# A change to a kernel

A Trainium2 kernel in raw Bass. Each change is traced through the code before it is run; then its result is given, and at the end why.

## The inputs

From the reference program:

~~~python
D_MODEL = 1024
BATCH = 1
SEQ = 512
DEPTH = 2
DEC_BATCH = 8
DEC_SEQ = 16
PAST_LEN = 128
CHUNK = 64
N_EVEN = (DEPTH + 1) // 2
N_ODD = DEPTH // 2
N_HEADS = 8
N_KV_HEADS = 2
Q_PER_KV = N_HEADS // N_KV_HEADS
HEAD_DIM = 64
ATTN_WIDTH = N_HEADS * HEAD_DIM
KV_WIDTH = N_KV_HEADS * HEAD_DIM
WINDOW = 128
WINDOW_CHUNKS = WINDOW // CHUNK
N_BUCKETS = 32
MAX_DISTANCE = 128
CONV_WIDTH = D_MODEL // 2
CONV_K = 3
IN_WIDTH = ATTN_WIDTH + 2 * KV_WIDTH + 3 * CONV_WIDTH
MIX_WIDTH = ATTN_WIDTH + CONV_WIDTH
SPLIT_POINTS = (ATTN_WIDTH, ATTN_WIDTH + KV_WIDTH, ATTN_WIDTH + 2 * KV_WIDTH,
                ATTN_WIDTH + 2 * KV_WIDTH + CONV_WIDTH, ATTN_WIDTH + 2 * KV_WIDTH + 2 * CONV_WIDTH)
POOL_SIZES = (2, 4, 8, 16)
POOL_GROUPS = len(POOL_SIZES)
POOL_GROUP = D_MODEL // POOL_GROUPS
POOL_MAX = max(POOL_SIZES)
D_FF = 2816
EPS = 1e-6
NEG = -1e30
kernel_name = "hybrid_streaming_encoder_step"
_drawn_inputs = setup_inputs
def setup_inputs(seed: int = 0) -> dict:
    key = jax.random.key(seed)
    ks = jax.random.split(key, 20)
    f32 = jnp.float32
    def nrm(k, shape, s):
        return s * jax.random.normal(k, shape, f32)
    lc = min(WINDOW, PAST_LEN)
    return {
        "x_prompt": nrm(ks[0], (BATCH, SEQ, D_MODEL), 1.0),
        "x_sample": nrm(ks[1], (DEC_BATCH, DEC_SEQ, D_MODEL), 1.0),
        "cache_attn_k": nrm(ks[2], (N_EVEN, DEC_BATCH, lc, N_KV_HEADS, HEAD_DIM), 1.0),
        "cache_attn_v": nrm(ks[3], (N_EVEN, DEC_BATCH, lc, N_KV_HEADS, HEAD_DIM), 1.0),
        "cache_conv": nrm(ks[4], (N_EVEN, DEC_BATCH, CONV_K - 1, CONV_WIDTH), 1.0),
        "cache_pool": nrm(ks[5], (N_ODD, DEC_BATCH, POOL_MAX - 1, D_MODEL), 1.0),
        "norm_g": 1.0 + nrm(ks[6], (DEPTH, 3, D_MODEL), 0.05),
        "ffn_w_gate": nrm(ks[7], (DEPTH, 2, D_MODEL, D_FF), D_MODEL ** -0.5),
        "ffn_w_up": nrm(ks[8], (DEPTH, 2, D_MODEL, D_FF), D_MODEL ** -0.5),
        "ffn_w_down": nrm(ks[9], (DEPTH, 2, D_FF, D_MODEL), D_FF ** -0.5),
        "mix_w_in": nrm(ks[10], (N_EVEN, D_MODEL, IN_WIDTH), D_MODEL ** -0.5),
        "mix_w_out": nrm(ks[11], (N_EVEN, MIX_WIDTH, D_MODEL), MIX_WIDTH ** -0.5),
        "conv_w": nrm(ks[12], (N_EVEN, CONV_K, CONV_WIDTH), CONV_K ** -0.5),
        "attn_sinks": nrm(ks[13], (N_EVEN, N_HEADS), 0.5),
        "rel_bias_table": nrm(ks[14], (N_BUCKETS, N_HEADS), 0.5),
        "pool_w": nrm(ks[15], (N_ODD, POOL_GROUPS, POOL_GROUP, POOL_GROUP), POOL_GROUP ** -0.5),
        "pool_scale": 1.0 + nrm(ks[16], (N_ODD, D_MODEL), 0.1),
        "final_norm_g": 1.0 + nrm(ks[17], (D_MODEL,), 0.05),
    }
def setup_inputs(seed=0):
    import zlib
    import numpy as np
    out = dict(_drawn_inputs(seed))
    spreads = {}
    factors = {'attn_sinks': 35.656, 'rel_bias_table': 2.917}
    for name, (base, spread) in spreads.items():
        noise = np.random.default_rng([zlib.crc32(name.encode()), seed]).standard_normal(out[name].shape)
        drawn = base * np.exp(spread * noise) if base else spread * noise
        out[name] = __import__('jax').numpy.asarray(drawn.astype(out[name].dtype))
    for name, factor in factors.items():
        out[name] = (out[name] * factor).astype(out[name].dtype)
    return out
~~~

## The kernel

This version passes the check below. Parts that the changes do not touch are left out, as marked.

~~~python
from contextlib import ExitStack
import numpy as np
import concourse.bass as bass
from concourse import mybir
F32 = mybir.dt.float32
F32R = mybir.dt.float32r
ACT = mybir.ActivationFunctionType
ALU = mybir.AluOpType
AX = mybir.AxisListType
P = 128
D_MODEL, D_FF = 1024, 2816
SEQ, STREAMS, T_NEW = 512, 8, 16
TOKENS = SEQ + STREAMS * T_NEW
# ... lines 14 to 20 stand in the diff
EPS = 1e-6
# ... lines 22 to 27 stand in the diff
IN_CHUNK = {"ffn0": 0, "mix": 22, "ffn1": 31, "ffn2": 53, "pool": 75, "ffn3": 76}
IN_CHUNKS = 98
IN_UNIT = {"ffn0": 0, "mix": 44, "ffn1": 62, "ffn2": 106, "ffn3": 150}
OUT_UNIT = {"ffn0": 0, "mix": 48, "ffn1": 64, "ffn2": 112, "pool": 160, "ffn3": 176}
OUT_CHUNK = {"ffn0": 0, "mix": 24, "ffn1": 32, "ffn2": 56, "ffn3": 80}
# ... lines 33 to 38 stand in the diff
PAIRED = [(a, h) for i in range(4) for h in (0, 1) for a in (2 * i, 2 * i + 1)]
HALVES = [(a, h) for h in (0, 1) for a in range(8)]
MIX_UNITS = [(0, 0), (0, 1)] + [(2 * i + 1 + a, h) for i in range(4) for h in (0, 1) for a in (0, 1)]
ATTN_UNITS = NCHUNK + STREAMS // 2
# ... lines 43 to 48 stand in the diff
def steps(eng, n, body, peel_first=False, peel_last=False):
    lo, hi = int(peel_first), n - int(peel_last)
    if peel_first:
        body(0)
    if hi - lo == 1:
        body(lo)
    elif hi > lo:
        with eng.Fori(lo, hi) as i:
            body(i)
    if peel_last:
        body(n - 1)
def bucket_one_hot():
    out = np.zeros((NBUCKETS, LINE), np.float32)
    for i in range(LINE - 1):
# ... lines 63 to 66 left out
        else:
            b = 8
            while b < 15 and n * n >= 64 * 2 ** (b - 7):
# ... lines 70 to 84 stand in the diff
        def sbuf(name, shape, dt=F32):
            return keep(nc.sbuf_tensor(name, shape, dt))
        def over(name, shape, at, dt=F32):
            return nc.alloc_sbuf_tensor_at(name, shape, dt, offset=at)
        base = -(-nc.sbuf_base // 32) * 32
        a_hi = sbuf("a_hi", [P, 8, TOKENS], F32R)
        a_lo = sbuf("a_lo", [P, 8, TOKENS], F32R)
        out_hi = sbuf("out_hi", [P, 2, 8, P], F32R)
        out_lo = sbuf("out_lo", [P, 2, 8, P], F32R)
        A_HI, A_LO = base, base + 8 * TOKENS * 4
# ... lines 95 to 98 left out
        in_hi = sbuf("in_hi", [P, 2, 2, 8, P], F32R)
# ... lines 100 to 102 left out
        ss = sbuf("ss", [P, 2, HALF])
        rstd = sbuf("rstd", [P, 2, HALF])
        t1 = sbuf("t1", [P, 2, HALF])
        t2 = sbuf("t2", [P, 2, HALF])
        mean_w = sbuf("mean_w", [P, P])
        ident = sbuf("ident", [P, P])
        eps = sbuf("eps", [P, 8])
# ... lines 110 to 115 stand in the diff
        vs_nat = over("vs_nat", [T_NEW, STREAMS, P], arena + 4096)
        ck_t = over("ck_t", [P, STREAMS, P], arena + 8192)
# ... lines 118 to 132 left out
        kv_rows = over("kv_rows", [P, 3, P], A_HI + 18080)
        ck_nat = over("ck_nat", [P, STREAMS, P], A_LO + 12800)
# ... lines 135 to 155 stand in the diff
        in_landed = [sem(f"in_landed{i}") for i in range(2)]
        out_landed = [sem(f"out_landed{i}") for i in range(2)]
        start_landed = [sem(f"x_landed{i}") for i in range(5)]
        vec_landed, const_landed, line_stored, bias_landed = sem("vec_landed"), sem("const_landed"), sem("line_stored"), sem("bias_landed")
        cache_landed, pool_landed = sem("cache_landed"), sem("pool_landed")
        stored = sem("stored")
        in_hi_done, in_split = sem("in_hi_done"), sem("in_split")
        out_hi_done, out_split = sem("out_hi_done"), sem("out_split")
        in_mm, in_read = sem("in_mm"), sem("in_read")
        gate_scaled, silu_done, hidden_done, hidden_hi, hidden_lo = (
            sem("gate_scaled"), sem("silu_done"), sem("hidden_done"), sem("hidden_hi"), sem("hidden_lo"))
        out_mm, x_updated = sem("out_mm"), sem("x_updated")
        sq_done, ss_done, xg_hi_done, xg_lo_done = sem("sq_done"), sem("ss_done"), sem("xg_hi_done"), sem("xg_lo_done")
        rms_done = sem("rms_done")
        mean_mm, rstd_done, ss_cleared = sem("mean_mm"), sem("rstd_done"), sem("ss_cleared")
        pool_ready, dve_ready = sem("pool_ready"), sem("dve_ready")
# ... lines 172 to 178 stand in the diff
        cache_copied = sem("cache_copied")
        u_cleared, tap0_done, conv_done = sem("u_cleared"), sem("tap0_done"), sem("conv_done")
        branch_done, branch_hi, branch_lo = sem("branch_done"), sem("branch_hi"), sem("branch_lo")
        tail_turned, tail_copied = sem("tail_turned"), sem("tail_copied")
        scores_mm, scores_biased, max_done, exp_done = sem("scores_mm"), sem("scores_biased"), sem("max_done"), sem("exp_done")
# ... lines 184 to 196 stand in the diff
            return t1[:, i]
        def attn_views(t, a):
            if t < NCHUNK:
                dst = a[:, 0:4, t * CHUNK:(t + 1) * CHUNK].rearrange("p (a g) q -> p a g q", a=2)
                src = psum[:, 4:6, 384:512].rearrange("p a (g q) -> p a g q", g=2)
            else:
                s = 2 * (t - NCHUNK)
                dst = a[:, 0:4, SEQ + s * T_NEW:SEQ + (s + 2) * T_NEW].rearrange("p j (s t) -> p s j t", s=2)
                src = psum[:, 4:6, 384:448].rearrange("p s (j t) -> p s j t", j=4)
            return dst, src
        def conv_views(j, half, tap):
            if half == 0:
# ... lines 209 to 216 stand in the diff
            def in_free(n):
                wait(sp, in_split, 2 * n - 2)
# ... lines 219 to 258 left out
            def load_pool():
                n = IN_CHUNK["pool"]
                in_free(n)
                for t in range(2):
                    src = pool_w[0, 2 * t:2 * t + 2].rearrange("g (k p) c -> p (g k) c", p=P)
                    dst = in_raw[:, n % 2, t].rearrange("p (q m) c -> p q (m c)", m=2)
                    sp.dma_start(dst, src).then_inc(in_landed[n % 2], 16)
# ... lines 266 to 272 stand in the diff
                    steps(sp, 3, lambda i: load_ffn_out(phase, layer, which, g, 2 + 2 * i))
                    if g < 2:
# ... lines 275 to 299 left out
            load_ffn("ffn1", 0, 1, start_ffn_in("ffn2", 1, 0), start_ffn_out("ffn2", 1, 0))
            load_ffn("ffn2", 1, 0, pool_then_ffn3, start_ffn_out("ffn3", 1, 1))
# ... lines 302 to 315 stand in the diff
                pe.matmul(dst, w_hi, v_hi, start=first, stop=False)
                pe.matmul(dst, w_hi, v_lo, start=False, stop=False)
                return pe.matmul(dst, w_lo, v_hi, start=False, stop=last)
# ... lines 319 to 324 stand in the diff
                for t in range(2):
                    if t and between:
# ... lines 327 to 331 left out
            def xg_ready(m, half):
                wait(pe, xg_lo_done, 16 * SPLIT_NORM[m] + (16 if half else first_half_count(m)))
            def out_unit(phase, c, d, group_k, v, half, ready):
# ... lines 335 to 341 left out
                last.then_inc(out_mm, 1)
            def ffn(phase, index):
                m = NORM[phase]
                for g, gk in enumerate(GROUPS):
                    f0 = sum(GROUPS[:g])
                    def in_body(i, peeled):
                        n = IN_CHUNK[phase] + f0 + 2 * i
                        u = IN_UNIT[phase] + 2 * f0 + 4 * i
                        for q, (j, half) in enumerate(((0, 0), (1, 0), (0, 1), (1, 1))):
# ... lines 351 to 356 stand in the diff
                        with pe.Fori(1, gk // 2) as i:
# ... lines 358 to 360 left out
                    hidden = 44 * index + 2 * (f0 + gk)
                    def out_body(i):
# ... lines 363 to 370 stand in the diff
            for half in range(2):
                for s, (tile, lo, hi) in enumerate(((0, 0, 128), (1, 0, 128), (2, 0, 64)) if half == 0 else ((2, 64, 128), (3, 0, 128), (4, 0, 128))):
                    pe.wait_ge(start_landed[tile], 16)
                for d in range(KT):
                    i = half * 8 + d
                    wait(pe, x_ready, i - 3)
                    at = 0
# ... lines 378 to 493 left out
            for p, (d, half) in enumerate(PAIRED):
                if p in (0, 2):
                    pe.wait_ge(branch_lo, 6 + 2 * half)
                    pe.wait_ge(attn_lo, ATTN_UNITS)
# ... lines 498 to 546 stand in the diff
                for t in range(2):
                    act.activation(in_hi[:, slot, t], in_raw[:, slot, t], ACT.Copy).then_inc(in_hi_done, 1)
            def out_hi_split(d, landed, k, used):
                wait(act, out_landed[d % 2], landed)
                wait(act, out_mm, used)
                act.activation(out_hi[:, d % 2, 0:k], out_raw[:, d % 2, 0:k], ACT.Copy).then_inc(out_hi_done, 1)
            def toward_norm(m, p, d, half, v):
                if v is not None:
                    act.wait_ge(x_updated, v + 1)
                wait(act, ss_done, 16 * m + p - 1)
                act.activation(sq(p % 2), x[:, d, cols(half)], ACT.Square).then_inc(sq_done, 1)
                if m in SPLIT_NORM:
                    act.activation(xg_hi[:, d, cols(half)], x[:, d, cols(half)], ACT.Copy,
                                   scale=vec[:, bass.ds(8 * m + d, 1)]).then_inc(xg_hi_done, 1)
            def ffn(phase, index):
                after = AFTER[phase]
                for g, gk in enumerate(GROUPS):
# ... lines 564 to 583 left out
                    elif end:
                        steps(act, gk // 2 - 1, in_body)
                        in_body(gk // 2 - 1, False)
# ... lines 587 to 595 stand in the diff
                                j = q - 2
                                if isinstance(i, int) and i == 3 and g == 2:
# ... lines 598 to 608 stand in the diff
                if tile == 0:
# ... lines 610 to 614 left out
            act.activation(vec[:, :], psum[:, 7, 0:V_ROWS], ACT.Copy).then_inc(vec_ready, 1)
            act.wait_ge(vec_ready, 1)
            def start_tile(i):
                half, d = i // 8, i % 8
                act.wait_ge(x_turned, i + 1)
                act.activation(x[:, d, cols(half)], psum[:, i % 4, 0:HALF], ACT.Copy).then_inc(x_ready, 1)
# ... lines 621 to 624 left out
            in_hi_split(0, 0, 0, False)
# ... lines 626 to 633 stand in the diff
            ffn("ffn0", 0)
# ... lines 635 to 719 left out
            act.activation(conv_rows[:, :], psum[0:18, 7, :], ACT.Copy).then_inc(tail_copied, 1)
            for p, (d, half) in enumerate(PAIRED):
                toward_norm(NORM["ffn1"], p, d, half, OUT_UNIT["mix"] + p)
                if half:
                    if d < 6:
# ... lines 725 to 762 stand in the diff
                for t in range(2):
                    wait(dve, in_hi_done, split + t + 1)
                    dve.tensor_tensor(in_lo[:, slot, t], in_raw[:, slot, t], in_hi[:, slot, t].bitcast(F32), ALU.subtract).then_inc(in_split, 1)
            def out_lo_split(slot, c, k):
                wait(dve, out_hi_done, c + 1)
                dve.tensor_tensor(out_lo[:, slot, 0:k], out_raw[:, slot, 0:k], out_hi[:, slot, 0:k].bitcast(F32), ALU.subtract).then_inc(out_split, 1)
            def toward_norm(m, p, d, half):
                wait(dve, sq_done, 16 * m + p + 1)
# ... lines 771 to 776 stand in the diff
                    dve.scalar_tensor_tensor(xg_lo[:, d, cols(half)], x[:, d, cols(half)], vec[:, bass.ds(8 * m + d, 1)],
                                             xg_hi[:, d, cols(half)].bitcast(F32), ALU.mult, ALU.subtract).then_inc(xg_lo_done, 1)
            def update_x(v, d, half, bank, scale):
                wait(dve, out_mm, v + 1)
# ... lines 781 to 790 stand in the diff
                for g, gk in enumerate(GROUPS):
# ... lines 792 to 818 left out
                    elif phase == "ffn3" and g == 2:
                        steps(dve, gk // 2 - 1, in_body)
# ... lines 821 to 842 stand in the diff
            dve.memset(ss[:, 1], 0.0).then_inc(ss_cleared, 1)
            dve.memset(stats[:], 0.0).then_inc(dve_ready, 1)
            dve.wait_ge(vec_ready, 1)
            for i in range(16):
                toward_norm(0, i, i % 8, i // 8)
# ... lines 848 to 855 stand in the diff
            def bias_scores(t):
# ... lines 857 to 978 left out
            for p, (d, half) in enumerate(PAIRED):
# ... lines 980 to 1050 stand in the diff
            pool.wait_ge(ident_cleared, 1)
            pool.affine_select(out=ident[:], in_=ident[:], compare_op=ALU.not_equal, fill=1.0, base=0,
# ... lines 1053 to 1079 left out
            for t in range(ATTN_UNITS):
                n = min(t + 1, 3) * CHUNK if t < NCHUNK else PAST + T_NEW
                pool.wait_ge(inv_done, t + 1)
                for q in range(4 if t < NCHUNK else 2):
                    rows = probs[:, q // 2, q % 2, 1:1 + n]
                    last = pool.tensor_scalar(rows, rows, stats[:, 2, q:q + 1], None, ALU.mult)
                last.then_inc(probs_done, 1)
# ... lines 1087 to 1128 stand in the diff
OUTPUTS = [(1, SEQ, D_MODEL), (STREAMS, T_NEW, D_MODEL), (1, 1, WINDOW, 2, HD), (1, 1, WINDOW, 2, HD), (1, 1, 2, 512),
# ... lines 1130 to 1140 left out
    for i, shape in enumerate(OUTPUTS):
# ... lines 1142 to 1145 left out
~~~

## The check

Each version is built for the chip and then run in the instruction-level simulator with its race detector on. The run must end, and the outputs must be finite and agree with the reference within bounds. A version can fail by a data race, a semaphore race, a deadlock, NaN or inf, wrong values, a read of memory that it has not written, or a refusal by the build. The simulator fills memory that was never written with NaN and refuses most reads of bytes that still belong to an earlier tile. The race detector takes semaphore waits and drains, with what follows from them, as order. Queue order serves between TensorE's matmuls and transposes, except in the row-tile case below; on another engine it does not order a compute instruction's write after an earlier compute instruction's read, whatever the distance. It also counts as data races, when nothing orders them, two engines on one PSUM bank and 32-partition quadrant, reads included; two matmuls from different row tiles of one tiling mode into one bank and quadrant; and two Pool instructions in which different Q7 cores both read or both write the same 16 partitions, the cores being counted from each operand's start partition. A wait on an engine's compute instruction covers its earlier compute instructions. Most reads of SBUF or PSUM bytes last written under another tensor's name are refused, padding included.

## Change 1, to the kernel above

~~~diff
--- before.py
+++ after.py
@@ -14,7 +14,7 @@
 HALF = TOKENS // 2
 KT = D_MODEL // P
 FT = D_FF // P
-GROUPS = (8, 8, 6)
+GROUPS = (6, 8, 8)
 CHUNK, WINDOW, HD = 64, 128, 64
 NCHUNK = SEQ // CHUNK
 PAST = 128
@@ -22,6 +22,7 @@
 SCALE = HD ** -0.5
 POOL_SIZES = (2, 4, 8, 16)
 HIST = 15
+BAND = 4 * P + 16
 NBUCKETS = 32
 LINE = 256
 CONV_T = 4
@@ -33,6 +34,7 @@
 OUT_LANDED = {"ffn0": (0, 16), "mix": (192, 48), "ffn1": (384, 16), "ffn2": (576, 16), "ffn3": (768, 16)}
 NORM = {"ffn0": 0, "mix": 1, "ffn1": 2, "ffn2": 3, "pool": 4, "ffn3": 5, "end": 6}
 SPLIT_NORM = {0: 0, 1: 1, 2: 2, 3: 3, 5: 4}
+ROWS_NORM = {4: 0, 6: 1}
 AFTER = {"ffn0": "mix", "mix": "ffn1", "ffn1": "ffn2", "ffn2": "pool", "pool": "ffn3", "ffn3": "end"}
 V_SCALE, V_CONV, V_ROWS = 56, 64, 76
 MIX_CHUNKS = [("kv", 0), ("q", 0), ("q", 1), ("conv", 0), ("conv", 1), ("conv", 2), ("conv", 3), ("gate", 0), ("gate", 1)]
@@ -43,6 +45,8 @@
 ATTN_FROM = 4
 def first_half_count(m):
     return 8 if m in (0, 5) else 14
+def first_k(phase):
+    return 8 if phase == "mix" else GROUPS[0]
 def wait(eng, sem, value):
     if not isinstance(value, int) or value > 0:
         eng.wait_ge(sem, value)
@@ -70,15 +74,23 @@
                 b += 1
         out[b + (16 if rel > 0 else 0), i] = 1.0
     return out
-def inverse_counts():
-    t = np.arange(16)
-    return np.stack([1.0 / np.minimum(t + 1, w) for w in POOL_SIZES]).astype(np.float32)
+def pooling_bands():
+    out = np.zeros((P, len(POOL_SIZES), BAND), np.float32)
+    r, c = np.arange(P)[:, None], np.arange(P)[None, :]
+    for i, w in enumerate(POOL_SIZES):
+        near = (c - r >= 0) & (c - r < w)
+        out[:, i, 0:P] = near / w - (r == c)
+        out[:, i, P:2 * P] = near / np.minimum(c + 1, w) - (r == c)
+        out[:, i, 2 * P:3 * P] = (near & (r // T_NEW == c // T_NEW)) / w - (r == c)
+        out[:, i, 3 * P:4 * P] = ((r // HIST == c // T_NEW) & (c % T_NEW - (r % HIST - HIST) < w)) / w
+        out[:, i, 4 * P:4 * P + 15] = (P + c[:, :15] - r < w) / w
+    return out
 def build(nc, ins, outs):
     (x_prompt, x_sample, cache_k, cache_v, cache_conv, cache_pool, norm_g, w_gate, w_up, w_down, w_in, w_out,
      conv_w, sinks, bias_table, pool_w, pool_scale, final_g) = ins
     (y_prompt, y_sample, new_k_p, new_v_p, new_conv_p, new_pool_p, new_k_s, new_v_s, new_conv_s, new_pool_s) = outs
     one_hot_dram = nc.inline_tensor(bucket_one_hot(), name="bucket_one_hot").ap()
-    inv_count_dram = nc.inline_tensor(inverse_counts(), name="inverse_counts").ap()
+    bands_dram = nc.inline_tensor(pooling_bands(), name="pooling_bands").ap()
     line_dram = nc.dram_tensor("bias_lines", (8, CHUNK, LINE), F32, kind="Internal").ap()
     with ExitStack() as stack:
         keep = stack.enter_context
@@ -110,6 +122,7 @@
         vec = sbuf("vec", [P, V_ROWS])
         sink_p = sbuf("sink_p", [P, 2, 2, 1])
         sink_s = sbuf("sink_s", [P, 1])
+        row_rstd = sbuf("row_rstd", [P, 8])
         stats = sbuf("stats", [P, 3, 4])
         arena = -(-nc.sbuf_base // 32) * 32
         v_nat = over("v_nat", [P, NCHUNK, P], arena)
@@ -135,21 +148,15 @@
         cconv_nat = over("cconv_nat", [16, CONV_T * P], A_LO + 16896)
         x_nat = over("x_nat", [P, 5, D_MODEL], A_HI)
         vec_nat = over("vec_nat", [V_ROWS, P], A_LO)
-        y_nat = over("y_nat", [P, 5, D_MODEL], A_HI)
+        y_nat = over("y_nat", [P, 5, D_MODEL], arena)
         one_hot = over("one_hot", [NBUCKETS, LINE], A_LO + 512)
         table = over("table", [NBUCKETS, 8], A_LO + 1536)
         line = over("line", [8, LINE], A_LO + 1568)
-        hp_p = over("hp_p", [P, KT, HIST + SEQ], arena)
-        hp_s = over("hp_s", [P, KT, STREAMS, HIST + T_NEW], arena + 16864)
+        h_rows = over("h_rows", [P, 5, D_MODEL], arena)
+        h_hist = over("h_hist", [STREAMS * HIST, D_MODEL], arena + 20480)
         XG_HI, XG_LO = OUT_HI + 16384 + 20480, OUT_HI + 16384 + 2 * 20480
-        cpool_nat = over("cpool_nat", [STREAMS * HIST, D_MODEL], XG_HI)
-        inv_count = over("inv_count", [P, 4, 16], XG_LO)
-        fresh = over("fresh", [P, 2, 16], XG_LO + 256)
-        diff = over("diff", [P, 2, 2, HALF], XG_LO + 384)
-        win = over("win", [P, 2, 2, HALF + HIST], XG_LO + 5504)
-        win_s = over("win_s", [P, 2, 2, STREAMS, HIST + T_NEW], XG_LO + 10880)
-        pool_rows = over("pool_rows", [STREAMS * HIST, 2, D_MODEL], XG_HI + 4096)
-        h_tail = over("h_tail", [P, KT, STREAMS * HIST], XG_HI + 12288)
+        bands = over("bands", [P, len(POOL_SIZES), BAND], XG_HI)
+        xg = over("xg", [P, KT, TOKENS], XG_LO)
         psum = keep(nc.psum_tensor("psum", [P, 8, 512], F32))
         def sem(name):
             return keep(nc.semaphore(name))
@@ -172,7 +179,6 @@
         vec_turned, vec_ready = sem("vec_turned"), sem("vec_ready")
         x_turned, x_ready = sem("x_turned"), sem("x_ready")
         line_mm, line_ready = sem("line_mm"), sem("line_ready")
-        y_ready, y_turned, y_copied = sem("y_ready"), sem("y_turned"), sem("y_copied")
         u_done, tap1_done, tail_kept = sem("u_done"), sem("tap1_done"), sem("tail_kept")
         kv_turned, kv_copied = sem("kv_turned"), sem("kv_copied")
         vs_turned, ck_turned, cconv_turned = sem("vs_turned"), sem("ck_turned"), sem("cconv_turned")
@@ -184,13 +190,10 @@
         max_found, ident_cleared = sem("max_found"), sem("ident_cleared")
         inv_done, probs_done, probs_turned, probs_copied = sem("inv_done"), sem("probs_done"), sem("probs_turned"), sem("probs_copied")
         values_mm, attn_hi, attn_lo = sem("values_mm"), sem("attn_hi"), sem("attn_lo")
-        h_tail_ready = sem("h_tail_ready")
-        h_ready, pool_hist, pool_hist_mm, pool_step = sem("h_ready"), sem("pool_hist"), sem("pool_hist_mm"), sem("pool_step")
-        win_done, win_s_done, diff_s_done = sem("win_done"), sem("win_s_done"), sem("diff_s_done")
-        diff_done, diff_hi, diff_lo = sem("diff_done"), sem("diff_hi"), sem("diff_lo")
+        band_mm, band_hi, band_lo = sem("band_mm"), sem("band_hi"), sem("band_lo")
+        xg_done, row_sums_mm, row_rms_done, row_rstd_done = sem("xg_done"), sem("row_sums_mm"), sem("row_rms_done"), sem("row_rstd_done")
+        rows_turned, rows_left, rows_right = sem("rows_turned"), sem("rows_left"), sem("rows_right")
         kv_stored, conv_stored, rows_stored = sem("kv_stored"), sem("conv_stored"), sem("rows_stored")
-        y_copied_b = sem("y_copied_b")
-        rows_turned, rows_copied = sem("rows_turned"), sem("rows_copied")
         def cols(half, lo=0, hi=HALF):
             return slice(half * HALF + lo, half * HALF + hi)
         def sq(i):
@@ -209,8 +212,6 @@
                 return [(conv_y[:, j, 0:HALF], u_p[:, j % 2, tap:tap + HALF])]
             return [(conv_y[:, j, HALF:SEQ], u_p[:, j % 2, HALF + tap:SEQ + tap]),
                     (conv_y[:, j, SEQ:].rearrange("p (s t) -> p s t", s=STREAMS), u_s[:, j % 2, :, tap:tap + T_NEW])]
-        def g_level(level):
-            return {1: 0, 2: 1, 4: 0, 8: 1, 16: 0}[level]
         block = keep(nc.Block())
         @block.sync
         def _(sp):
@@ -266,7 +267,7 @@
             def load_ffn(phase, layer, which, next_in, next_out):
                 for g in range(3):
                     f0 = sum(GROUPS[:g]) + 2
-                    n_in = 4 if g < 2 else 2
+                    n_in = GROUPS[g] // 2 - (g == 2)
                     steps(sp, n_in, lambda i: load_ffn_in(phase, layer, which, f0 + 2 * i))
                     if g == 2:
                         next_in()
@@ -302,14 +303,14 @@
             load_one_in("ffn3", 1, 1, 1)
             load_ffn("ffn3", 1, 1, lambda: None, lambda: None)
             for tile in range(5):
-                sp.wait_ge(y_copied, tile + 1)
-                sp.wait_ge(y_copied_b, tile + 1)
+                sp.wait_ge(rows_left, 5 + tile + 1)
+                sp.wait_ge(rows_right, 5 + tile + 1)
                 dst = y_prompt[0, tile * P:(tile + 1) * P] if tile < 4 else y_sample.rearrange("s t d -> (s t) d")
                 sp.dma_start(dst, y_nat[:, tile]).then_inc(stored, 16)
             sp.wait_ge(stored, 16 * 5)
             sp.wait_ge(conv_stored, 16 * 2)
             sp.wait_ge(kv_stored, 16 * 4)
-            sp.wait_ge(rows_stored, 16 * 2)
+            sp.wait_ge(rows_stored, 16 * 9)
         @block.tensor
         def _(pe):
             def product(dst, w_hi, w_lo, v_hi, v_lo, first, last):
@@ -319,6 +320,21 @@
             def norm_mean(m, half):
                 wait(pe, ss_done, 16 * m + (16 if half else first_half_count(m)))
                 pe.matmul(psum[:, 6 + half, 0:HALF], mean_w[:], ss[:, half], start=True, stop=True).then_inc(mean_mm, 1)
+            def row_sums(r, tiles):
+                m = NORM[("pool", "end")[r]]
+                wait(pe, ss_done, 16 * m + (14 if tiles[0] == 0 else 16))
+                for tile in tiles:
+                    last = pe.matmul(psum[:, 6, tile:tile + 1], ss[:].rearrange("p a t -> p (a t)")[:, tile * P:(tile + 1) * P],
+                                     mean_w[:, 0:1], start=True, stop=True)
+                last.then_inc(row_sums_mm, 1)
+            def turn_rows(r, tile):
+                wait(pe, xg_done, 16 * r + (14 if tile < 2 else 16))
+                wait(pe, rows_left, 5 * r + tile - 1)
+                wait(pe, rows_right, 5 * r + tile - 1)
+                for d in range(KT):
+                    last = pe.transpose(psum[:, 2 * (tile % 2) + d // 4, (d % 4) * P:(d % 4 + 1) * P],
+                                        xg[:, d, tile * P:(tile + 1) * P], ident[:, :])
+                last.then_inc(rows_turned, 1)
             def in_unit(phase, n, slot, j, u, half, between=None):
                 wait(pe, in_split, 2 * n + 2)
                 wait(pe, in_read, u - 1)
@@ -351,6 +367,8 @@
                             if peeled and g == 0 and j == 0:
                                 xg_ready(m, half)
                                 norm_mean(m, half)
+                            if peeled and index == 3 and q == 1:
+                                pe.wait_ge(x_updated, OUT_UNIT["ffn3"])
                             in_unit(phase, n + j, (IN_CHUNK[phase] + j) % 2, q % 2, u + q, half)
                     if g == 0:
                         in_body(0, True)
@@ -363,8 +381,13 @@
                         c = OUT_CHUNK[phase] + 8 * g + 2 * i
                         v = OUT_UNIT[phase] + 16 * g + 4 * i
                         for q, (j, half) in enumerate(((0, 0), (1, 0), (0, 1), (1, 1))):
+                            if rows is not None and isinstance(i, int) and i == 3 and q == 3:
+                                row_sums(rows, (0, 1))
+                                turn_rows(rows, 0)
+                                turn_rows(rows, 1)
                             out_unit(phase, c + j, j, gk, v + q, half, (hidden_lo, hidden - 2 + 2 * half) if j == 0 else None)
-                    steps(pe, 4, out_body, peel_first=(index == 0 and g == 0))
+                    rows = ROWS_NORM.get(NORM[AFTER[phase]]) if g == 2 else None
+                    steps(pe, 4, out_body, peel_first=(index == 0 and g == 0), peel_last=rows is not None)
             pe.wait_ge(pool_ready, 1)
             pe.wait_ge(vec_landed, 16 * 4)
             pe.transpose(psum[:, 7, 0:V_ROWS], vec_nat[:, :], ident[0:V_ROWS, 0:V_ROWS]).then_inc(vec_turned, 1)
@@ -498,49 +521,59 @@
                 out_unit("mix", OUT_CHUNK["mix"] + d, d, 8, OUT_UNIT["mix"] + p, half, None)
             ffn("ffn1", 1)
             ffn("ffn2", 2)
-            m = NORM["pool"]
-            norm_mean(m, 0)
-            norm_mean(m, 1)
+            row_sums(0, (2, 3, 4))
+            for tile in (2, 3, 4):
+                turn_rows(0, tile)
             pe.wait_ge(pool_landed, 16 * 2)
-            for d in range(KT):
-                last = pe.transpose(psum[:, d // 4, (d % 4) * P:(d % 4) * P + STREAMS * HIST],
-                                    cpool_nat[:, d * P:(d + 1) * P], ident[0:STREAMS * HIST, 0:STREAMS * HIST])
-            last.then_inc(pool_hist_mm, 1)
-            pe.wait_ge(pool_hist, 2)
-            pe.wait_ge(h_tail_ready, 1)
-            for d in range(KT):
-                pe.transpose(psum[0:HIST, d // 4, (d % 4) * P:(d % 4 + 1) * P], hp_p[:, d, SEQ:SEQ + HIST], ident[:, :])
-                last = pe.transpose(psum[0:STREAMS * HIST, 2 + d // 4, (d % 4) * P:(d % 4 + 1) * P], h_tail[:, d, :], ident[:, :])
-            last.then_inc(rows_turned, 1)
+            pe.wait_ge(rows_left, 5)
+            pe.wait_ge(rows_right, 5)
+            pe.wait_ge(x_updated, OUT_UNIT["pool"])
+            for i in range(2 * KT):
+                g, half, d = i // 4, i // 2 % 2, 2 * (i // 4) + i % 2
+                wait(pe, band_lo, i - 3)
+                dst = psum[:, 4 + (i + 2) % 4]
+                c = slice(d * P, d * P + P)
+                own, first, new, old = (bands[:, g, k * P:(k + 1) * P] for k in range(4))
+                spill = bands[:, g, 4 * P:4 * P + 15]
+                if half == 0:
+                    parts = [(0, first, 0), (1, own, 128), (2, own[:, 0:64], 256), (0, spill, 128), (1, spill, 256)]
+                else:
+                    parts = [(2, own[:, 64:128], 0), (3, own, 64), (4, new, 192), (2, spill, 64)]
+                for q, (tile, band, at) in enumerate(parts):
+                    last = pe.matmul(dst[:, at:at + band.shape[1]], h_rows[:, tile, c], band, start=(q == 0), stop=(half == 0 and q == 4))
+                if half:
+                    last = pe.matmul(dst[:, 192:320], h_hist[:, c], old[0:STREAMS * HIST], start=False, stop=True)
+                last.then_inc(band_mm, 1)
             n = IN_CHUNK["pool"]
             pe.wait_ge(in_split, 2 * n + 2)
             for p, (d, half) in enumerate(HALVES):
                 v = OUT_UNIT["pool"] + p
                 wait(pe, x_updated, v - 1)
-                pe.wait_ge(diff_lo, 4 * half + d // 2 + 1)
+                pe.wait_ge(band_lo, min(4 * (d // 2) + 2 * half + 2, 16))
                 for k in range(2):
                     block_at = ((d // 2) * 2 + k) * 2 + d % 2
-                    last = product(psum[:, 4 + p % 2, 0:HALF], in_hi[:, n % 2, block_at // 8, block_at % 8],
+                    last = product(psum[:, 2 + p % 2, 0:HALF], in_hi[:, n % 2, block_at // 8, block_at % 8],
                                    in_lo[:, n % 2, block_at // 8, block_at % 8],
                                    a_hi[:, (d // 2) * 2 + k, cols(half)], a_lo[:, (d // 2) * 2 + k, cols(half)], k == 0, k == 1)
                 last.then_inc(out_mm, 1)
             ffn("ffn3", 3)
-            m = NORM["end"]
-            norm_mean(m, 0)
-            norm_mean(m, 1)
-            for tile in range(5):
-                pe.wait_ge(y_ready, 8 if tile < 2 else 16)
-                wait(pe, y_copied, tile - 1)
-                wait(pe, y_copied_b, tile - 1)
-                for d in range(KT):
-                    last = pe.transpose(psum[:, 2 * (tile % 2) + d // 4, (d % 4) * P:(d % 4 + 1) * P],
-                                        x[:, d, tile * P:(tile + 1) * P], ident[:, :])
-                last.then_inc(y_turned, 1)
+            row_sums(1, (2, 3, 4))
+            for tile in (2, 3, 4):
+                turn_rows(1, tile)
         @block.scalar
         def _(act):
             def rms(m, half):
-                act.wait_ge(mean_mm, 2 * m + half + 1)
+                act.wait_ge(mean_mm, 2 * SPLIT_NORM[m] + half + 1)
                 act.activation(rstd[:, half], psum[:, 6 + half, 0:HALF], ACT.Sqrt, bias=eps[:, 0:1]).then_inc(rms_done, 1)
+            def row_rms(r, part):
+                act.wait_ge(row_sums_mm, 2 * r + part + 1)
+                c = slice(0, 2) if part == 0 else slice(2, 5)
+                act.activation(row_rstd[:, c], psum[:, 6, c], ACT.Sqrt, bias=eps[:, 0:1]).then_inc(row_rms_done, 1)
+            def rows_out(r, tile):
+                act.wait_ge(rows_turned, 5 * r + tile + 1)
+                act.wait_ge(row_rstd_done, 2 * r + (1 if tile < 2 else 2))
+                act.activation((h_rows, y_nat)[r][:, tile, 0:512], psum[:, 2 * (tile % 2)], ACT.Copy,
+                               scale=row_rstd[:, tile:tile + 1]).then_inc(rows_left, 1)
             def in_hi_split(slot, n_by_two, used, after_q):
                 wait(act, in_landed[slot], 32 * (n_by_two + 1) + 32 * after_q)
                 wait(act, in_mm, used)
@@ -587,9 +620,15 @@
                     else:
                         steps(act, gk // 2, in_body, peel_last=(index == 0 and g == 2))
                     landed0, per = OUT_LANDED[phase]
+                    rows = ROWS_NORM.get(NORM[after]) if g == 2 else None
                     def out_body(i):
                         v = OUT_UNIT[phase] + 16 * g + 4 * i
                         for q in range(4):
+                            if rows is not None and isinstance(i, int) and i == 3 and q == 3:
+                                act.wait_ge(*((conv_stored, 16 * 2), (rows_stored, 16 * 9))[rows])
+                                row_rms(rows, 0)
+                                rows_out(rows, 0)
+                                rows_out(rows, 1)
                             if g == 2:
                                 toward_norm(NORM[after], 4 * i + q, 2 * i + q % 2, q // 2, v + q)
                             if q >= 2:
@@ -598,11 +637,11 @@
                                     if after == "mix" or after == "end":
                                         continue
                                     nxt = "ffn3" if after == "pool" else after
-                                    out_hi_split(j, OUT_LANDED[nxt][0] + OUT_LANDED[nxt][1], 8, v + q + 1)
+                                    out_hi_split(j, OUT_LANDED[nxt][0] + OUT_LANDED[nxt][1], first_k(nxt), v + q + 1)
                                 else:
                                     k = gk if not (isinstance(i, int) and i == 3) else GROUPS[g + 1]
                                     out_hi_split(j, landed0 + per * (4 * g + i + 2), k, v + q + 1)
-                    steps(act, 4, out_body, peel_last=g > 0)
+                    steps(act, 4, out_body, peel_last=g != 1)
             for tile in range(5):
                 src = x_prompt[0, tile * P:(tile + 1) * P] if tile < 4 else x_sample.rearrange("s t d -> (s t) d")
                 act.dma_start(x_nat[:, tile], src).then_inc(start_landed[tile], 16)
@@ -626,8 +665,8 @@
             for i in range(8, 16):
                 start_tile(i)
             in_hi_split(1, 0, 0, False)
-            out_hi_split(0, 16, 8, 0)
-            out_hi_split(1, 16, 8, 0)
+            out_hi_split(0, 16, GROUPS[0], 0)
+            out_hi_split(1, 16, GROUPS[0], 0)
             act.wait_ge(line_mm, 1)
             act.activation(line[:, :], psum[0:8, 5, 0:LINE], ACT.Copy).then_inc(line_ready, 1)
             act.wait_ge(dve_ready, 1)
@@ -725,38 +764,25 @@
                         landed = OUT_LANDED["mix"][0] + 48 * ((d + 2) // 2 + 1)
                     else:
                         landed = OUT_LANDED["ffn1"][0] + 16
-                    out_hi_split(d, landed, 8, OUT_UNIT["mix"] + p + 1)
+                    out_hi_split(d % 2, landed, 8 if d < 6 else GROUPS[0], OUT_UNIT["mix"] + p + 1)
             ffn("ffn1", 1)
             ffn("ffn2", 2)
-            rms(NORM["pool"], 0)
-            rms(NORM["pool"], 1)
-            act.wait_ge(conv_stored, 16 * 2)
-            act.wait_ge(pool_hist_mm, 1)
-            for b in range(2):
-                act.activation(hp_s[:, 4 * b:4 * b + 4, :, 0:HIST],
-                               psum[:, b].rearrange("p (a c) -> p a c", a=4)[:, :, 0:STREAMS * HIST].rearrange("p a (s t) -> p a s t", s=STREAMS),
-                               ACT.Copy).then_inc(pool_hist, 1)
-            act.wait_ge(rows_turned, 1)
-            act.activation(pool_rows[0:HIST, 0], psum[0:HIST, 0:2], ACT.Copy).then_inc(rows_copied, 1)
-            act.activation(pool_rows[:, 1], psum[0:STREAMS * HIST, 2:4], ACT.Copy).then_inc(rows_copied, 1)
-            for i in range(8):
-                half, g = i // 4, i % 4
-                act.wait_ge(diff_done, i + 1)
-                if half:
-                    act.wait_ge(diff_s_done, g + 1)
-                act.activation(a_hi[:, 2 * g:2 * g + 2, cols(half)], diff[:, i % 2], ACT.Copy).then_inc(diff_hi, 1)
-            act.wait_ge(rows_stored, 16 * 2)
+            row_rms(0, 1)
+            for tile in (2, 3, 4):
+                rows_out(0, tile)
+            for i in range(2 * KT):
+                half, d = i // 2 % 2, 2 * (i // 4) + i % 2
+                act.wait_ge(band_mm, i + 1)
+                act.activation(a_hi[:, d, cols(half)], psum[:, 4 + (i + 2) % 4, 0:HALF], ACT.Copy).then_inc(band_hi, 1)
             for p, (d, half) in enumerate(HALVES):
                 toward_norm(NORM["ffn3"], p, d, half, OUT_UNIT["pool"] + p)
             n = IN_CHUNK["pool"]
             wait(act, out_mm, OUT_UNIT["pool"] + 16)
             in_hi_split(n % 2, (n + 2) // 2, 0, True)
             ffn("ffn3", 3)
-            rms(NORM["end"], 0)
-            rms(NORM["end"], 1)
-            for tile in range(5):
-                act.wait_ge(y_turned, tile + 1)
-                act.activation(y_nat[:, tile, 0:512], psum[:, 2 * (tile % 2)], ACT.Copy).then_inc(y_copied, 1)
+            row_rms(1, 1)
+            for tile in (2, 3, 4):
+                rows_out(1, tile)
         @block.vector
         def _(dve):
             def in_lo_split(slot, split):
@@ -771,6 +797,8 @@
                 wait(dve, ss_done, 16 * m + p)
                 dve.wait_ge(ss_cleared, 2 * m + 2)
                 dve.tensor_tensor(ss[:, half], ss[:, half], sq(p % 2), ALU.add).then_inc(ss_done, 1)
+                if m in ROWS_NORM:
+                    dve.tensor_scalar(xg[:, d, cols(half)], x[:, d, cols(half)], vec[:, bass.ds(8 * m + d, 1)], None, ALU.mult).then_inc(xg_done, 1)
                 if m in SPLIT_NORM:
                     sm = SPLIT_NORM[m]
                     wait(dve, xg_hi_done, 16 * sm + p + 1)
@@ -781,10 +809,19 @@
                 dve.scalar_tensor_tensor(x[:, d, cols(half)], psum[:, bank, 0:HALF], scale, x[:, d, cols(half)],
                                          ALU.mult, ALU.add).then_inc(x_updated, 1)
             def norm_factor(m, half):
-                dve.wait_ge(rms_done, 2 * m + half + 1)
+                dve.wait_ge(rms_done, 2 * SPLIT_NORM[m] + half + 1)
                 dve.reciprocal(rstd[:, half], rstd[:, half]).then_inc(rstd_done, 1)
                 dve.memset(ss[:, half], 0.0).then_inc(ss_cleared, 1)
-                dve.wait_ge(rstd_done, 2 * m + half + 1)
+                dve.wait_ge(rstd_done, 2 * SPLIT_NORM[m] + half + 1)
+            def row_factor(r, part):
+                dve.wait_ge(row_rms_done, 2 * r + part + 1)
+                c = slice(0, 2) if part == 0 else slice(2, 5)
+                dve.reciprocal(row_rstd[:, c], row_rstd[:, c]).then_inc(row_rstd_done, 1)
+                dve.wait_ge(row_rstd_done, 2 * r + part + 1)
+            def rows_out(r, tile):
+                dve.wait_ge(rows_turned, 5 * r + tile + 1)
+                dve.tensor_scalar((h_rows, y_nat)[r][:, tile, 512:1024], psum[:, 2 * (tile % 2) + 1], row_rstd[:, tile:tile + 1],
+                                  None, ALU.mult).then_inc(rows_right, 1)
             def ffn(phase, index):
                 m, after = NORM[phase], AFTER[phase]
                 dve.wait_ge(ss_done, 16 * m + 16)
@@ -821,22 +858,28 @@
                         in_body(gk // 2 - 1, split=False)
                     else:
                         steps(dve, gk // 2, in_body)
+                    rows = ROWS_NORM.get(NORM[after]) if g == 2 else None
                     def out_body(i):
                         v = OUT_UNIT[phase] + 16 * g + 4 * i
                         for q in range(4):
                             half, b = q // 2, q % 2
+                            if rows is not None and isinstance(i, int) and i == 3 and q == 3:
+                                dve.wait_ge(*((conv_stored, 16 * 2), (rows_stored, 16 * 9))[rows])
+                                row_factor(rows, 0)
+                                rows_out(rows, 0)
+                                rows_out(rows, 1)
                             update_x(v + q, 2 * i + b, half, 4 + b, 0.5)
-                            if g == 2:
-                                toward_norm(NORM[after], 4 * i + q, 2 * i + b, half)
                             if half:
                                 last = isinstance(i, int) and i == 3
                                 if last and g == 2:
                                     if after not in ("mix", "end"):
                                         nxt = "ffn3" if after == "pool" else after
-                                        out_lo_split(b, OUT_CHUNK[nxt] + b, 8)
+                                        out_lo_split(b, OUT_CHUNK[nxt] + b, first_k(nxt))
                                 else:
                                     out_lo_split(b, OUT_CHUNK[phase] + 8 * g + 2 * i + 2 + b, GROUPS[g + 1] if last else gk)
-                    steps(dve, 4, out_body, peel_last=g > 0)
+                            if g == 2:
+                                toward_norm(NORM[after], 4 * i + q, 2 * i + b, half)
+                    steps(dve, 4, out_body, peel_last=g != 1)
             dve.memset(mean_w[:], 1.0 / D_MODEL)
             dve.memset(eps[:], EPS)
             dve.memset(ss[:, 0], 0.0).then_inc(ss_cleared, 1)
@@ -848,8 +891,8 @@
                 if i == 7:
                     in_lo_split(0, 0)
             in_lo_split(1, 2)
-            out_lo_split(0, 0, 8)
-            out_lo_split(1, 1, 8)
+            out_lo_split(0, 0, GROUPS[0])
+            out_lo_split(1, 1, GROUPS[0])
             ffn("ffn0", 0)
             def keys(t):
                 return min(t + 1, 3) * CHUNK if t < NCHUNK else PAST + T_NEW
@@ -980,71 +1023,26 @@
                 update_x(OUT_UNIT["mix"] + p, d, half, 4 + d % 2, 1.0)
                 toward_norm(NORM["ffn1"], p, d, half)
                 if half:
-                    out_lo_split(d % 2, OUT_CHUNK["mix"] + d + 2, 8)
+                    out_lo_split(d % 2, OUT_CHUNK["mix"] + d + 2, 8 if d < 6 else GROUPS[0])
             ffn("ffn1", 1)
             ffn("ffn2", 2)
-            m = NORM["pool"]
-            g_of = lambda mm, d: vec[:, 8 * mm + d:8 * mm + d + 1]
-            for half in range(2):
-                norm_factor(m, half)
-                if half == 0:
-                    dve.wait_ge(conv_stored, 16 * 2)
-                    dve.memset(hp_p[:, :, 0:HIST], 0.0)
-                for d in range(KT):
-                    if half == 0:
-                        dve.scalar_tensor_tensor(hp_p[:, d, HIST:HIST + HALF], x[:, d, 0:HALF], g_of(m, d), rstd[:, 0],
-                                                 ALU.mult, ALU.mult).then_inc(h_ready, 1)
-                    else:
-                        w = SEQ - HALF
-                        dve.scalar_tensor_tensor(hp_p[:, d, HIST + HALF:], x[:, d, HALF:SEQ], g_of(m, d), rstd[:, 1, 0:w], ALU.mult, ALU.mult)
-                        dve.scalar_tensor_tensor(hp_s[:, d, :, HIST:], x[:, d, SEQ:].rearrange("p (s t) -> p s t", s=STREAMS), g_of(m, d),
-                                                 rstd[:, 1, w:].rearrange("p (s t) -> p s t", s=STREAMS), ALU.mult, ALU.mult).then_inc(h_ready, 1)
-            dve.wait_ge(h_ready, 16)
-            dve.wait_ge(pool_landed, 16 * 2)
-            wins = 0
-            for i in range(8):
-                half, g = i // 4, i % 4
-                w = POOL_SIZES[g]
-                t0, nt = (0, HALF) if half == 0 else (HALF, SEQ - HALF)
-                tiles = slice(2 * g, 2 * g + 2)
-                src, level, size = hp_p[:, tiles, t0 + 16 - w:t0 + HIST + nt], 1, nt + w - 1
-                while level < w:
-                    size -= level
-                    dst = win[:, g_level(level), :, 0:size]
-                    dve.tensor_tensor(dst, src[:, :, 0:size], src[:, :, level:level + size], ALU.add).then_inc(win_done, 1)
-                    wins += 1
-                    dve.wait_ge(win_done, wins)
-                    src, level = dst, 2 * level
-                wait(dve, diff_lo, i - 1)
-                h = hp_p[:, tiles, HIST + t0:HIST + t0 + nt]
-                first = 16 if half == 0 else 0
-                if first:
-                    for t in range(2):
-                        dve.tensor_tensor(fresh[:, t], src[:, t, 0:16], inv_count[:, g], ALU.mult)
-                for t in range(2):
-                    last = dve.scalar_tensor_tensor(diff[:, i % 2, t, first:nt], src[:, t, first:nt], 1.0 / w, h[:, t, first:nt], ALU.mult, ALU.subtract)
-                if first:
-                    last.then_inc(win_done, 1)
-                    wins += 1
-                    dve.wait_ge(win_done, wins)
-                    last = dve.tensor_tensor(diff[:, i % 2, :, 0:16], fresh[:], h[:, :, 0:16], ALU.subtract)
-                last.then_inc(diff_done, 1)
-                dve.wait_ge(diff_done, i + 1)
-                dve.wait_ge(diff_hi, i + 1)
-                dve.tensor_tensor(a_lo[:, tiles, cols(half)], diff[:, i % 2], a_hi[:, tiles, cols(half)].bitcast(F32), ALU.subtract).then_inc(diff_lo, 1)
+            row_factor(0, 1)
+            dve.memset(ss[:], 0.0).then_inc(ss_cleared, 2)
+            for tile in (2, 3, 4):
+                rows_out(0, tile)
+            for i in range(2 * KT):
+                half, d = i // 2 % 2, 2 * (i // 4) + i % 2
+                dve.wait_ge(band_hi, i + 1)
+                dve.tensor_tensor(a_lo[:, d, cols(half)], psum[:, 4 + (i + 2) % 4, 0:HALF], a_hi[:, d, cols(half)].bitcast(F32),
+                                  ALU.subtract).then_inc(band_lo, 1)
             for p, (d, half) in enumerate(HALVES):
-                update_x(OUT_UNIT["pool"] + p, d, half, 4 + p % 2, vec[:, V_SCALE + d:V_SCALE + d + 1])
+                update_x(OUT_UNIT["pool"] + p, d, half, 2 + p % 2, vec[:, V_SCALE + d:V_SCALE + d + 1])
                 toward_norm(NORM["ffn3"], p, d, half)
             in_lo_split(IN_CHUNK["pool"] % 2, 2 * (IN_CHUNK["pool"] + 2))
             ffn("ffn3", 3)
-            m = NORM["end"]
-            for half in range(2):
-                norm_factor(m, half)
-                for d in range(KT):
-                    dve.scalar_tensor_tensor(x[:, d, cols(half)], x[:, d, cols(half)], g_of(m, d), rstd[:, half], ALU.mult, ALU.mult).then_inc(y_ready, 1)
-            for tile in range(5):
-                dve.wait_ge(y_turned, tile + 1)
-                dve.tensor_copy(y_nat[:, tile, 512:1024], psum[:, 2 * (tile % 2) + 1]).then_inc(y_copied_b, 1)
+            row_factor(1, 1)
+            for tile in (2, 3, 4):
+                rows_out(1, tile)
         @block.gpsimd
         def _(pool):
             pool.memset(ident[:], 0.0).then_inc(ident_cleared, 1)
@@ -1087,42 +1085,15 @@
             pool.wait_ge(tail_copied, 1)
             pool.dma_start(new_conv_p[0, 0], conv_rows[0:2, :]).then_inc(conv_stored, 16)
             pool.dma_start(new_conv_s[0].rearrange("s t c -> (s t) c"), conv_rows[2:18, :]).then_inc(conv_stored, 16)
-            pool.wait_ge(out_mm, OUT_UNIT["pool"])
-            pool.dma_start(cpool_nat[:, :], cache_pool[0].rearrange("s t c -> (s t) c")).then_inc(pool_landed, 16)
-            pool.dma_start(inv_count[:, :, :].rearrange("p a b -> p (a b)"),
-                           bass.AP(inv_count_dram.tensor, 0, [[0, P], [1, 64]])).then_inc(pool_landed, 16)
-            pool.wait_ge(h_ready, 16)
-            pool.tensor_copy(h_tail[:, :, :].rearrange("p k (s t) -> p k s t", s=STREAMS), hp_s[:, :, :, T_NEW:]).then_inc(h_tail_ready, 1)
-            pool.wait_ge(pool_hist, 2)
-            wins = 0
-            for g in range(4):
-                w = POOL_SIZES[g]
-                level, size = 1, T_NEW + w - 1
-                wait(pool, diff_s_done, g)
-                srcs = [hp_s[:, 2 * g + t, :, 16 - w:] for t in range(2)]
-                while level < w:
-                    size -= level
-                    dsts = [win_s[:, g_level(level), t, :, 0:size] for t in range(2)]
-                    for t in range(2):
-                        last = pool.tensor_tensor(dsts[t], srcs[t][:, :, 0:size], srcs[t][:, :, level:level + size], ALU.add)
-                    last.then_inc(win_s_done, 1)
-                    wins += 1
-                    pool.wait_ge(win_s_done, wins)
-                    srcs, level = dsts, 2 * level
-                for t in range(2):
-                    last = pool.tensor_scalar(win_s[:, g_level(w), t, :, 0:T_NEW], srcs[t][:, :, 0:T_NEW], 1.0 / w, None, ALU.mult)
-                last.then_inc(win_s_done, 1)
-                wins += 1
-                pool.wait_ge(win_s_done, wins)
-                pool.wait_ge(diff_lo, g + 3)
-                for t in range(2):
-                    last = pool.tensor_tensor(diff[:, g % 2, t, SEQ - HALF:].rearrange("p (s t) -> p s t", s=STREAMS),
-                                              win_s[:, g_level(w), t, :, 0:T_NEW], hp_s[:, 2 * g + t, :, HIST:], ALU.subtract)
-                last.then_inc(diff_s_done, 1)
-                if g == 0:
-                    pool.wait_ge(rows_copied, 2)
-                    pool.dma_start(new_pool_p[0, 0], pool_rows[0:HIST, 0]).then_inc(rows_stored, 16)
-                    pool.dma_start(new_pool_s[0].rearrange("s t c -> (s t) c"), pool_rows[:, 1]).then_inc(rows_stored, 16)
+            pool.wait_ge(out_mm, OUT_UNIT["ffn2"] + 33)
+            pool.wait_ge(conv_stored, 16 * 2)
+            pool.dma_start(h_hist[:, :], cache_pool[0].rearrange("s t c -> (s t) c")).then_inc(pool_landed, 16)
+            pool.dma_start(bands[:, :, :], bands_dram).then_inc(pool_landed, 16)
+            pool.wait_ge(rows_left, 5)
+            pool.wait_ge(rows_right, 5)
+            pool.dma_start(new_pool_p[0, 0], h_rows[P - HIST:P, 3]).then_inc(rows_stored, 16)
+            for i in range(STREAMS):
+                pool.dma_start(new_pool_s[0, i], h_rows[i * T_NEW + 1:(i + 1) * T_NEW, 4]).then_inc(rows_stored, 16)
 INPUTS = ["x_prompt", "x_sample", "cache_attn_k", "cache_attn_v", "cache_conv", "cache_pool", "norm_g", "ffn_w_gate",
           "ffn_w_up", "ffn_w_down", "mix_w_in", "mix_w_out", "conv_w", "attn_sinks", "rel_bias_table", "pool_w",
           "pool_scale", "final_norm_g"]
~~~

### Trace

1. Hunks in diff order.
   - Constants: `GROUPS` becomes (6, 8, 8). `BAND` = 528, `ROWS_NORM` and `first_k` are new.
   - `pooling_bands` replaces `inverse_counts`.
   - SBUF: `row_rstd` adds 32 bytes. `h_rows`/`y_nat` sit at `arena`, `h_hist` at `arena + 20480`, `bands` at `XG_HI`, `xg` at `XG_LO`. The `hp_*`, `win*` and `diff` buffers go.
   - Semaphores for bands, row sums and turned rows replace the older ones.
   - SP: new `n_in`, and new final waits.
   - PE: `row_sums`, `turn_rows`, the band matmuls, pool products in banks 2/3, and an extra wait in ffn3.
   - ACT and DVE: `row_rms`, `row_factor`, `rows_out`, `out_lo_split` moved before `toward_norm`, and peeling changed to `g != 1`.
   - Pool: two loads and nine stores.

2. Does the regrouping keep load counts? `n_in = GROUPS[g] // 2 - (g == 2)` gives 3, 4, 3. With `f0` = 2, 8, 16 the loads cover chunks 2..7, 8..15 and 16..21, and the start pair makes 22. PE's `hidden` ends at 12, 28, 44 per phase. The output split at i=3 of g=0 takes `GROUPS[1]` = 8, and `peel_last=g != 1` makes that i an integer. Group 1 to 2 is 8 to 8, so no peel is needed. First slots use `GROUPS[0]` = 6 at start, `8 if d < 6 else GROUPS[0]` after mix, and `first_k(nxt)` elsewhere. The bodies of `load_ffn_out` and the in-phase are left out, so a hard-coded trip number there cannot be excluded.

3. Renumbered norm semaphores. `norm_mean` now runs only for m = 0, 1, 2, 3, 5, and both `rms` and `norm_factor` use `2 * SPLIT_NORM[m] + half + 1`. m=5 therefore waits 9 and 10, which are the 9th and 10th increments. `ss_cleared` reaches 10 after m=3, and pool needs 2·4+2 = 10. The memset with `.then_inc(ss_cleared, 2)` gives 12, which m=5 needs. m=5 gives 14, which m=6 needs. Is an increment of two on a compute instruction legal? The Trainium skill's overview lists compute increments as 1 and DMA increments as 16. It names no refusal of 2, so a small build risk stays open.

4. Can the row work inside i=3 of group 2 deadlock? PE before q=3 waits `ss_done` 16m+14. Units 0..13 include i=3 q=0,1, all already issued. DVE reaches q=3 after unit 14 and waits `row_rms_done`, which ACT gives after `row_sums_mm`. ACT at q=2 needs `x_updated` for unit 14 and `out_mm` for it, both before PE's block. DVE's moved `out_lo_split` at q=2 waits `out_hi_done`; ACT does that split after `toward_norm(14)`, whose `ss_done` need is units 0..12. At q=3, ACT's `toward_norm(15)` needs units 0..13, and the split follows. No cycle appears.

5. Row sums. Tiles 0 and 1 read `ss` columns 0..255, all half 0 and complete at 14, while DVE's unit 14 writes only half 1. The output is [128,1] at bank 6 column `tile`. The second call waits 16 norm units. The sixteenth comes from DVE after `row_factor`, so ACT's read of bank 6 is over before PE writes it again. `start=True` clears bits, not data. The memset of `ss` follows `row_factor(0, 1)`, which implies that PE has finished reading.

6. Does DVE's `xg` read see its own fresh `x`? `toward_norm` first waits `sq_done`, and ACT's square waited `x_updated`, so this RAW is closed by semaphores. `xg` covers the old `xg_lo`, whose last reader is the in-phase. The output units that DVE waits for come after it in PE order. Tile 1 ends at column 256, so units 14/15 writing columns 320 and up do not touch it. Tile 2 spans both halves and waits 16r+16.

7. Transpose banks. Tile 0 uses 0/1, tile 1 uses 2/3, and tile 2 uses 0/1 after `rows_left` and `rows_right` reach 5r+1. In the first call, banks 0..3 were drained because an earlier output unit waited for full `hidden_lo`. ACT reads the even bank and DVE the odd one, so no bank is shared.

8. Arena lifetimes. ACT and DVE wait `conv_stored` before round 0. `h_rows` takes 20480 bytes and `h_hist` ends at 24576, against 24800 before. Pool's DMA waits `out_mm` ≥ 112+33 = 145, the first unit of group 2, by which point PE's reads of `xg_hi` are complete. `bands` is 4·528·4 = 8448 bytes, inside `xg_hi`. In round 1 both writers of `y_nat` wait `rows_stored` 16·9, and one plus eight stores give exactly nine. PE's reads of `h_rows` precede the output units they depend on.

9. Band matmuls, i = 0, 1, 2, 3, 4: banks 6, 7, 4, 5, 6. i=4 waits `band_lo` ≥ 1, which frees bank 6. Before i=0, PE waits `rows_left` 5, covering ACT's earlier bank 6 read, and `x_updated` 160 frees 4/5. At half 0 the first matmul with `start` clears the bank. Columns 128 and 256 then find clear bits and overwrite, and the 15-column spills at 128 and 256 add. Half 1 covers 0..63, 64..191 and 192..319, with the tile 2 spill at 64 and history at 192. Every one of the 320 columns is written. DVE reads a bank only after `band_hi`, while ACT has moved to another bank.

10. Values. `own` is near/w minus identity and `first` divides by min(c+1, w). `new` keeps streams apart. `old` uses distance c%16 − (r%15 − 15) < w for 120 rows. Spill distance P+c−r < w is the cross-tile window. Stored rows are tile 3 rows 113..127 and stream rows 1..15, which match a 15-token history. `h_rows` is x·g·rstd, as before.

11. Pool products use group g at count 4g+2·half+2. For d=7, half 1 that is 16, the total. Banks 2/3 are free after the rows waits, and `x_updated` v−1 protects reuse. In ffn3, q=1 waits `x_updated` 176. q=0 may start while DVE reads bank 2 or 3. Would q=0 touch those? The body of `in_unit` that chooses banks is left out; the wait's placement suggests 0/1 for q=0. `norm_mean` in banks 6/7 follows `band_lo` 16.

12. `row_rstd` rewritten in round 1: ACT and DVE reads of round 0 are behind `rows_left`/`rows_right` 5, which PE waited on before work that ACT later waits for. SP's output waits of 5+tile+1 need both halves of each row tile. Operands are legal: PSUM is touched only by PE, ACT and DVE, and Pool only starts DMAs from SBUF and DRAM.

13. Weighing. No printed line leads to a failure. The residual risks are left-out in-phase lines with the new group size, the increment by two, and the bank choice in `in_unit`. The riskiest new access is band unit 0 into bank 6 after ACT's `row_rms` read, closed by `pe.wait_ge(rows_left, 5)`. The forecast is a pass.

Verdict before the run: it passes the check (chance of passing: 77 in 100).

### Result

The version passed the check.

## Why change 1 passed

A near version failed with a data race:

~~~text
RaceCondition: Single-core race (core 0)
WRITE(y_nat_71) without proper synchronization with prior op READ(a_hi) which is PE instruction #14457, but this WRITE is only synchronized with PE instructions through #14446.
Prior Instruction I-8485 :  PE Matmult out=[dt.float32@psum_set+2560:[[4096, 128], [1, 320]]] in=[dt.float32r@a_hi_set+320:[[5120, 128], [1, 320]], dt.float32r@out_lo_set+1024:[[2048, 128], [1, 128]]] start_tensor_calc=False stop_tensor_calc=False tile_size=(128, 128) tile_position=(0, 0) 
[cut]
~~~

From that version to this one:

~~~diff
--- before.py
+++ after.py
@@ -149,5 +149,5 @@
         x_nat = over("x_nat", [P, 5, D_MODEL], A_HI)
         vec_nat = over("vec_nat", [V_ROWS, P], A_LO)
-        y_nat = over("y_nat", [P, 5, D_MODEL], A_HI)
+        y_nat = over("y_nat", [P, 5, D_MODEL], arena)
         one_hot = over("one_hot", [NBUCKETS, LINE], A_LO + 512)
         table = over("table", [NBUCKETS, 8], A_LO + 1536)
@@ -626,6 +626,5 @@
                         for q in range(4):
                             if rows is not None and isinstance(i, int) and i == 3 and q == 3:
-                                if rows == 0:
-                                    act.wait_ge(conv_stored, 16 * 2)
+                                act.wait_ge(*((conv_stored, 16 * 2), (rows_stored, 16 * 9))[rows])
                                 row_rms(rows, 0)
                                 rows_out(rows, 0)
@@ -866,6 +865,5 @@
                             half, b = q // 2, q % 2
                             if rows is not None and isinstance(i, int) and i == 3 and q == 3:
-                                if rows == 0:
-                                    dve.wait_ge(conv_stored, 16 * 2)
+                                dve.wait_ge(*((conv_stored, 16 * 2), (rows_stored, 16 * 9))[rows])
                                 row_factor(rows, 0)
                                 rows_out(rows, 0)
~~~

The easiest place to break was `rows_out(1, 0)` and `rows_out(1, 1)`, now run at i=3, q=3 of the last group of ffn3. In `out_body` PE issues `turn_rows(rows, 0)`, `turn_rows(rows, 1)`, then the last `out_unit`, which still reads `a_hi`. Of PE's instructions, `rows_turned` covers only the earlier ones.

The near version kept `y_nat` at `A_HI`. Its message pairs a write of `y_nat` with a matmul reading `a_hi` at +320 (half 1), weights `out_lo` slot 1, into bank 5: a j=1, half=1 unit. The write is ordered through #14446. Eight transposes of tile 1 and three matmuls of `product` make 11, which gives #14457, so the write is likely tile 0's. Its engine is not named.

Here `y_nat` sits at `arena`, away from `a_hi`. Those bytes held `h_rows`, which the Pool queue's nine DMAs read, so ACT and DVE wait for `rows_stored` at 16·9. PE's reads of `h_rows` ended before the pool output units. Without that wait: not run.

The kernel before the change could use `A_HI`, because its `y_turned` transposes followed every output unit. The deciding rule, that a wait on an engine's compute instruction covers that engine's earlier compute instructions and not its later ones, follows from the check's text, and the message shows it.

The trace in hindsight. The forecast was right. Step 8 decided it: it gave `y_nat` its `rows_stored` wait of 16·9 and counted the nine stores. It never set the early `y_nat` writes against PE's unfinished last unit, which is why `A_HI` would fail.

Step 12 is false as written: "Pool only starts DMAs". Pool also runs `pool.affine_select` and `pool.tensor_scalar`; only its added lines are limited to waits and DMAs.

Step 2 (bodies of `load_ffn_out` and the in-phase), step 7 (banks 0..3 drained) and step 11 (banks in `in_unit`) rested on left-out lines. The pass settles those doubts for build and simulator, and shows that both accept `.then_inc(ss_cleared, 2)`. It settles nothing about the chip.

To carry over. When an output stage is moved ahead of the last matmul unit, check that its buffer does not overlay an operand which that unit still reads, since a semaphore on earlier transposes does not cover it. Then check that every reader of the buffer's new bytes, DMAs included, is waited for.
